# A change to a kernel

A Trainium2 kernel in Tile for eight cores. Each change is traced through the code before it is run; then its result is given, and at the end why.

## The inputs

From the reference program:

~~~python
D_MODEL = 1024
BATCH = 1
SEQ = 1024
DEPTH = 2
CTX_LEN = 256
GRID_W = 64
BLOCK = 128
WINDOW = 128
ROPE_BASE = 10000.0
EPS = 1e-6
NEG_INF = -1e30
H_A = 8
HKV_A = 2
G_A = H_A // HKV_A
HD_A = 64
SCALE_A = HD_A ** -0.5
H_B = 8
Q_LORA = 384
KV_LORA = 256
NOPE_B = 64
ROPE_B = 32
V_B = 64
SCALE_B = (NOPE_B + ROPE_B) ** -0.5
W_C = 512
CONV_K = 3
W_BRANCH = 512
IN_SIZES = (H_A * HD_A, HKV_A * HD_A, HKV_A * HD_A, W_BRANCH,
            Q_LORA, KV_LORA, ROPE_B, W_BRANCH,
            W_C, W_C, W_C, W_BRANCH,
            D_MODEL, D_MODEL, D_MODEL)
D_IN = sum(IN_SIZES)
kernel_name = "hybrid_gated_branch_diffusion_trunk"
_drawn_inputs = setup_float32
def setup_float32(seed: int = 0) -> dict:
    key = jax.random.key(0)
    ks = jax.random.split(key, 17)
    f32 = jnp.float32
    def nrm(k, shape, scale):
        return jax.random.normal(k, shape, f32) * scale
    return {
        "x": nrm(ks[0], (BATCH, SEQ, D_MODEL), 1.0),
        "c": nrm(ks[1], (BATCH, D_MODEL), 1.0),
        "ctx": nrm(ks[2], (BATCH, CTX_LEN, D_MODEL), 1.0),
        "c_ctx": nrm(ks[3], (D_MODEL,), 1.0),
        "w_mod": nrm(ks[4], (DEPTH, D_MODEL, 3 * D_MODEL), 0.5 * D_MODEL ** -0.5),
        "b_mod": nrm(ks[5], (DEPTH, 3 * D_MODEL), 0.01),
        "g_pre": 1.0 + nrm(ks[6], (DEPTH, D_MODEL), 0.05),
        "g_post": 1.0 + nrm(ks[7], (DEPTH, D_MODEL), 0.05),
        "w_in": nrm(ks[8], (DEPTH, D_MODEL, D_IN), D_MODEL ** -0.5),
        "sink": nrm(ks[9], (DEPTH, H_A), 1.0),
        "g_qa": 1.0 + nrm(ks[10], (DEPTH, Q_LORA), 0.05),
        "w_qb": nrm(ks[11], (DEPTH, Q_LORA, H_B * (NOPE_B + ROPE_B)), Q_LORA ** -0.5),
        "g_kva": 1.0 + nrm(ks[12], (DEPTH, KV_LORA), 0.05),
        "w_kvb": nrm(ks[13], (DEPTH, KV_LORA, H_B * (NOPE_B + V_B)), KV_LORA ** -0.5),
        "conv_w": nrm(ks[14], (DEPTH, CONV_K, W_C), CONV_K ** -0.5),
        "w_branch": nrm(ks[15], (DEPTH, 3, W_BRANCH, D_MODEL), W_BRANCH ** -0.5),
        "w_o": nrm(ks[16], (DEPTH, D_MODEL, D_MODEL), D_MODEL ** -0.5),
    }
def setup_float32(seed=0):
    import zlib
    import numpy as np
    out = dict(_drawn_inputs(seed))
    spreads = {}
    factors = {'b_mod': 3.01, 'g_post': 2.71, 'sink': 8.0, 'g_qa': 8.0, 'g_kva': 8.0}
    for name, (base, spread) in spreads.items():
        noise = np.random.default_rng([zlib.crc32(name.encode()), seed]).standard_normal(out[name].shape)
        drawn = base * np.exp(spread * noise) if base else spread * noise
        out[name] = jnp.asarray(drawn.astype(out[name].dtype))
    for name, factor in factors.items():
        out[name] = (out[name] * factor).astype(out[name].dtype)
    return out
def setup_inputs():
    return {k: jnp.asarray(v).astype(jnp.bfloat16) for k, v in setup_float32(0).items()}
~~~

## The kernel

This version passes the check below. Parts that the changes do not touch are left out, as marked.

~~~python
import numpy as np
import ml_dtypes
import concourse.bass as bass
from concourse import mybir
from concourse.kernels.custom_comms.mesh import tile_mesh_allgather_device, tile_mesh_alltoall_device
F16 = mybir.dt.float16
BF = mybir.dt.bfloat16
F32 = mybir.dt.float32
ALU = mybir.AluOpType
ACTF = mybir.ActivationFunctionType
AX = mybir.AxisListType.X
GROUPS = [list(range(8))]
EPS = 1e-6
TK = 160
# ... lines 15 to 27 left out
def _tables():
# ... lines 29 to 44 left out
    for r in range(8):
        t = slice(r * 128, (r + 1) * 128)
        tab[r, :, 0:128] = np.tile(ca[:, t], (4, 1))
        tab[r, :, 128:256] = np.tile(sa[:, t], (4, 1))
        C = np.concatenate([np.tile(cb[:, t], (2, 1)), np.ones((32, 32))], 1)
        S = np.concatenate([np.tile(sb[:, t], (2, 1)), np.zeros((32, 32))], 1)
        tq[:, r, :] = np.concatenate([np.ones((64, TK)), C, S], 0) * sc_b
        tab[r, 0:64, 256:416] = np.concatenate([C, S], 0)
# ... lines 53 to 77 left out
    E = np.concatenate([rot, rot2, rot, rot2], 0).T.copy()
    return tab, tq, msk.astype(ml_dtypes.bfloat16), perm.astype(np.float16), E
def kernel(tc, ins, outs):
    nc = tc.nc
    V, A, P, T = nc.vector, nc.scalar, nc.gpsimd, nc.tensor
# ... lines 83 to 101 left out
    with es:
        cp = es.enter_context(tc.tile_pool(name="const", bufs=1))
        wp = es.enter_context(tc.tile_pool(name="wring", bufs=NW))
        ap = es.enter_context(tc.tile_pool(name="act", bufs=1))
        sp = es.enter_context(tc.tile_pool(name="scr", bufs=2))
        pmm = es.enter_context(tc.tile_pool(name="pmm", bufs=3, space=bass.MemoryType.PSUM))
        pS = es.enter_context(tc.tile_pool(name="pS", bufs=3, space=bass.MemoryType.PSUM))
        pT = es.enter_context(tc.tile_pool(name="pT", bufs=1, space=bass.MemoryType.PSUM))
        pY = es.enter_context(tc.tile_pool(name="pY", bufs=1, space=bass.MemoryType.PSUM))
# ... lines 111 to 149 left out
        def after(inst, name):
# ... lines 151 to 153 left out
        def wload(l, c0, n=512, gate=None):
            win = ins["w_in"][l].rearrange("(k p) c -> p k c", p=128)
            t = wtile()
            for k in (0, 2, 4, 6):
                i = dma(t[:, k:k + 2, 0:n], win[:, k:k + 2, c0:c0 + n])
                if gate is not None and k == 0:
                    after(i, gate)
            return t
        def wload_lat(l, gate=None):
# ... lines 163 to 166 left out
            if gate is not None:
                after(i, gate)
# ... lines 169 to 182 left out
        def wload_rest(l, W, gate_at, gate):
# ... lines 184 to 202 left out
            for i in range(2):
# ... lines 204 to 206 left out
                W["o"].append(t)
# ... lines 208 to 220 left out
        pt = pT.tile([128, 512], BF, name="pt", tag="T")
        T.transpose(pt[:, 0:16], crow[:], idbf[0:16, 0:16])
        cT = pt[:, 0:16]
# ... lines 224 to 229 left out
        V.tensor_copy(out=sc4[:, 0:2, :], in_=sc[:].rearrange("p (c k) -> p c k", c=2))
# ... lines 231 to 256 left out
        for (src, n, off) in ((xin, 128, 0), (cin, 32, 128)):
            pt = pT.tile([128, 8, n], BF, name="pt", tag="T")
            for k in range(8):
                T.transpose(pt[:, k, :], src[:, k * 128:(k + 1) * 128], idbf[0:n, 0:n])
            V.tensor_copy(out=xT[:, :, off:off + n], in_=pt[:])
        pt = pT.tile([128, 512], BF, name="pt", tag="T")
        T.transpose(pt[:, 0:90], vrow[:], idbf[0:90, 0:90])
        T.transpose(pt[:, 128:152], wrow[:], idbf[0:24, 0:24])
        vec = cp.tile([128, 90], F32, name="vec")
        V.tensor_copy(out=vec[:], in_=pt[:, 0:90])
        cw = cp.tile([128, 2, 3, 4], F32, name="cw")
        V.tensor_copy(out=cw[:].rearrange("p a b c -> p (a b c)"), in_=pt[:, 128:152])
# ... lines 269 to 286 left out
        def warm(n):
            ps = mmt()
            for _ in range(n):
# ... lines 290 to 303 left out
        def parts(a, b):
            r = []
            if a < 128:
                r.append((0, a, min(b, 128)))
            if b > 128:
                r.append((1, max(a, 128), b))
# ... lines 310 to 342 left out
        def lat_norm(l, mine, st):
# ... lines 344 to 357 left out
            A.copy(mine[64:128, O_KR + a:O_KR + b], ps[64:128, 0:n])
# ... lines 359 to 364 left out
        def akv_x(l, W, h, mine):
# ... lines 366 to 373 left out
            A.copy(mine[:, O_VA:O_VA + 128], ps[:, 128:256])
# ... lines 375 to 379 left out
        def akv_c(l, W, h, mine):
# ... lines 381 to 386 left out
            A.copy(mine[:, O_KA + 128:O_KA + 160], ps[:, 0:32])
            A.copy(mine[:, O_VAC:O_VAC + 32], ps[:, 32:64])
# ... lines 389 to 396 left out
        units = []
        debt = [0.0]
        def fill(us):
            debt[0] += us
            while units and (debt[0] > 0.3 * units[0][0] or units[0][0] == 0.0):
                c, f = units.pop(0)
# ... lines 403 to 441 left out
        def layer(l, W, h, mine, Wn):
            last = l == 1
            N = 128 if last else TK
# ... lines 445 to 448 left out
            def proj_units(wts, n, rhs, evac, per, cost=None):
                us = []
                box = {}
                for i, (wt, c) in enumerate(wts):
                    def f(i=i, wt=wt, c=c):
                        o = i % per
                        if o == 0:
                            box["ps"] = mmt()
                        ps = box["ps"]
# ... lines 458 to 462 left out
                    us.append((8 * n / 1950.0, f))
                return us
            G = 2 if not last else 4
# ... lines 466 to 481 left out
            units.extend(proj_units([(W["qa"], i * 128) for i in range(4)], N, h, qa_evac, G))
# ... lines 483 to 493 left out
            units.extend(zu[:2])
            units.append((0.2, qa_rot))
            units.extend(zu[2:])
            units.extend(silu_units(W["za"], szA))
            units.extend(silu_units(W["zc"], szC))
# ... lines 499 to 501 left out
            units.extend(proj_units([(W["bc"], i * 128) for i in range(4)], N, h, bz_evac, G))
            if last:
                units[12:12] = state["late0"]
# ... lines 505 to 509 left out
            units.extend(gate_units(W["ga"], tga))
# ... lines 511 to 515 left out
            A.copy(kx[64:128], rx[64:128, :, O_KR:O_KR + 128])
# ... lines 517 to 521 left out
            def kproj(r0, rn):
# ... lines 523 to 527 left out
                A.copy(kx[0:64, r0:r0 + rn, :], pv[:, :, 0:128])
                V.tensor_copy(out=kc[0:64, r0:r0 + rn, :], in_=pv[:, :, 128:160])
            def qproj(r0, rn):
# ... lines 531 to 536 left out
                if not last:
                    V.tensor_tensor(qc[:, r0:r0 + rn, :], pv[:, :, 128:160], tq[:, r0:r0 + rn, 128:160], ALU.mult)
            def vproj(v):
# ... lines 540 to 544 left out
                A.copy(v[:, 0:8, :], ps[:].rearrange("p (t d) -> p t d", t=8))
# ... lines 546 to 551 left out
            if last:
# ... lines 553 to 574 left out
            if not last:
# ... lines 576 to 592 left out
            NC = 130 if last else 164
            zz = at([128, 4, 164], "zz")
            ccs = at([128, 4, 164], "ccs")
            def cc_evac(i0, g, pv):
                A.copy(ccs[:, i0:i0 + g, 0:NC], pv)
            def uc_evac(i0, g, pv):
                V.tensor_tensor(zz[:, i0:i0 + g, 0:NC], pv, ccs[:, i0:i0 + g, 0:NC], ALU.mult)
            units.extend(proj_units([(W["cc"], i * 128) for i in range(4)], NC, hC, cc_evac, 2))
            units.extend(proj_units([(W["uc"], i * 128) for i in range(4)], NC, hC, uc_evac, 2))
            yzA, yzB, yzC = at([128, 4, TK], "yzA"), at([128, 4, TK], "yzB"), at([128, 4, TK], "yzC")
            def conv(i):
                def f():
                    cv = sp.tile([128, 164], F32, name="cv", tag="cv")
                    c1 = cv[:, 1:NC - 1]
                    V.tensor_scalar(c1, zz[:, i, 0:NC - 2], cw[:, l, 0, i:i + 1], None, ALU.mult)
                    for t in (1, 2):
                        V.scalar_tensor_tensor(c1, zz[:, i, t:NC - 2 + t], cw[:, l, t, i:i + 1], c1, ALU.mult, ALU.add)
                    P.tensor_tensor(yzC[:, i, 0:128], cv[:, 1:129], bz[:, i, 0:128], ALU.mult)
                    if not last:
                        P.tensor_tensor(yzC[:, i, 128:160], cv[:, 131:163], bz[:, i, 128:160], ALU.mult)
                return f
            if not last:
                units.append((1.6, lambda: mod_part(1)))
            gcu = gate_units(W["gc"], tgc)
            for i in range(4):
                units.extend(gcu[2 * i:2 * i + 2])
                units.append((0.0, conv(i)))
            units.extend(gate_units(W["gb"], tgb))
            mbox = {}
            def get_macc():
                if "m" not in mbox:
                    mbox["m"] = sp.tile([128, 8, TK], F32, name="macc", tag="u", bufs=1)
                return mbox["m"]
            def merge_units(bi, yz, tg, first, n):
                us = []
                box = {}
                per = 2 if n > 128 else 4
                for dt in range(8):
                    def f(dt=dt):
                        o = dt % per
                        if o == 0:
                            box["ps"] = mmt()
                        ps = box["ps"]
# ... lines 636 to 638 left out
                        if o == per - 1:
                            c0 = dt - o
                            pv = ps[:, 0:per * n].rearrange("p (i t) -> p i t", i=per)
                            ma = get_macc()[:, c0:c0 + per, 0:n]
                            if first:
                                V.scalar_tensor_tensor(ma, tg[:, c0:c0 + per, 0:n], 1.0, pv, ALU.add, ALU.mult)
                            else:
                                tmp = sp.tile([128, 4, 128], F32, name="mb", tag="mb")
                                tv = tmp[:].rearrange("p a b -> p (a b)")[:, 0:per * n].rearrange("p (i t) -> p i t", i=per)
                                V.scalar_tensor_tensor(tv, tg[:, c0:c0 + per, 0:n], 1.0, pv, ALU.add, ALU.mult)
                                V.tensor_tensor(ma, ma, tv, ALU.add)
                    us.append((4 * n / 1950.0, f))
                return us
            if last:
                units.extend(state["late"])
            units.extend(merge_units(2, yzC, tgc, True, N))
            units.append((0.0, lambda: mbox.update(done=True)))
            slow = []
            if not last:
# ... lines 658 to 717 left out
                    P.tensor_tensor(cx["og"], cx["og"], rs[:].unsqueeze(1).broadcast_to([128, 8, 32]), ALU.mult)
                    P.tensor_tensor(xT[:, :, 128:160], xT[:, :, 128:160], cx["og"], ALU.add)
                    cx["sq"] = sp.tile([128, 8, 32], BF, name="sqc", tag="sqc")
                    P.tensor_tensor(cx["sq"][:], xT[:, :, 128:160], xT[:, :, 128:160], ALU.mult)
                def c_h():
                    rs = c_rs(o1024, 8, EPS)
                    t = c_tmp()
                    P.tensor_tensor(t, xT[:, :, 128:160], rs[:].unsqueeze(1).broadcast_to([128, 8, 32]), ALU.mult)
                    P.tensor_tensor(t, t, bc(av[:, 1, :, 1]), ALU.mult)
                    cx["h"] = sp.tile([128, 8, 32], F16, name="hnc", tag="m16c", bufs=1)
                    P.tensor_tensor(cx["h"][:], t, bc(modc[:, 1, 0:8, 1]), ALU.add)
                def c_lat():
                    hh, wkv = cx["h"], Wn["kv"]
                    ps = mmt()
                    for k in range(8):
                        for i in range(2):
                            T.matmul(ps[:, i * 32:(i + 1) * 32], lhsT=wkv[:, k, i * 128:(i + 1) * 128], rhs=hh[:, k, :],
                                     start=(k == 0 and i == 0), stop=(k == 7), skip_group_check=True)
                        T.matmul(ps[:, 128:160], lhsT=Wn["kr"][:, k, :], rhs=hh[:, k, :], start=False, stop=(k == 7),
                                 skip_group_check=True)
                        T.matmul(ps[:, 64:96], lhsT=wkv[:, k, 256:384], rhs=hh[:, k, :], start=False, stop=(k == 7),
                                 skip_group_check=True)
                        T.matmul(ps[:, 96:128], lhsT=wkv[:, k, 384:512], rhs=hh[:, k, :], start=False, stop=(k == 7),
                                 skip_group_check=True)
                    lc32 = c_tmp()
                    cx["l"] = lc32
                    A.copy(lc32[:, 0:5, :], ps[:, 0:160].rearrange("p (i t) -> p i t", i=5))
                    cx["sq"] = sp.tile([128, 8, 32], BF, name="sqc", tag="sqc")
                    P.tensor_tensor(cx["sq"][:, 0:2, :], lc32[:, 0:2, :], lc32[:, 0:2, :], ALU.mult)
                    cx["R"] = sp.tile([64, TK], F32, name="R", tag="R")
                    P.tensor_copy(out=cx["R"][0:32, 0:32], in_=lc32[0:32, 4, :])
                    P.memset(cx["R"][32:64, 0:32], 0.0)
                    P.tensor_copy(out=mn[:, O_KA + 128:O_KA + 160], in_=lc32[:, 2, :])
                    P.tensor_copy(out=mn[:, O_VAC:O_VAC + 32], in_=lc32[:, 3, :])
                def c_norm():
                    lc32 = cx["l"]
                    ps = mmt()
                    T.matmul(ps[:, 0:32], lhsT=Er[:], rhs=cx["R"][:, 0:32], start=True, stop=True)
                    A.copy(mn[64:128, O_KR + 128:O_KR + 160], ps[64:128, 0:32])
                    rs = c_rs(o256, 2, EPS)
                    for i in range(2):
                        P.tensor_scalar(lc32[:, i, :], lc32[:, i, :], gkva[:, 2 + i:3 + i], None, ALU.mult)
                        P.tensor_tensor(mn[:, O_LK + i * TK + 128:O_LK + i * TK + 160], lc32[:, i, :], rs[:], ALU.mult)
                slow = [c_init, c_merge(1, yzB, tgb), c_merge(0, yzA, tga), c_out(0), c_out(1)]
            nqt = 8 if last else 10
            lpB, nmB = at([128, 10, 3], "lpB", F32), at([128, 10, 3], "nmB", F32)
            lpA, nmA = at([128, 8, 3], "lpA", F32), at([128, 8, 3], "nmA", F32)
            V.memset(lpA[:], 1.0)
            V.tensor_copy(out=nmA[:, :, 2], in_=nsink[:, 8 * l:8 * l + 8])
            acc = {}
            ysend = at([64, 8, 128], "ysend")
            yR = at([64, 8, 128], "yR")
            ysc, yRc = at([64, 8, 32], "ysc"), at([64, 8, 32], "yRc")
            vctx = at([128, 2, 128], "vctx")
            yc_cc = None if last else Gather(yRc[:], ysc[:], "yc", rearrange="R p S t -> S p R t")
            def weights(E, key, nm3, l3, n):
                tag = key[0]
                nf = sp.tile([128, 4], F32, name="nf", tag="nf" + tag)[:, 0:n]
                g = sp.tile([128, 4, 3], F32, name="g", tag="g" + tag)
                gv = g[:, 0:n, :]
                lf = sp.tile([128, 4, 3], F32, name="lf", tag="lf" + tag)[:, 0:n, :]
                V.tensor_reduce(nf, nm3, axis=AX, op=ALU.min)
                V.tensor_tensor(gv, nf.unsqueeze(2).broadcast_to([128, n, 3]), nm3, ALU.subtract)
                A.activation(gv, gv, ACTF.Exp)
                E.tensor_tensor(lf, l3, gv, ALU.mult)
                if E is V:
                    V.tensor_reduce(nf, lf, axis=AX, op=ALU.add)
                else:
                    P.tensor_tensor(nf, lf[:, :, 0], lf[:, :, 1], ALU.add)
                    P.tensor_tensor(nf, nf, lf[:, :, 2], ALU.add)
                acc[key] = (g, nf, n)
            def norm_weights(E, key):
                g, nf, n = acc[key]
                gv = g[:, 0:n, :]
                V.reciprocal(nf, nf)
                E.tensor_tensor(gv, gv, nf.unsqueeze(2).broadcast_to([128, n, 3]), ALU.mult)
                return g
            def combine(E, out, y, g, n, C):
                yv = y[:, 0:n, 0:64 * C].rearrange("p t (c d) -> p t c d", c=C)
                E.tensor_tensor(yv, yv, g[:, 0:n, 0:C].unsqueeze(3).broadcast_to([128, n, C, 64]), ALU.mult)
# ... lines 798 to 806 stand in the diff
                        if t >= 8:
                            T.matmul(S[:, 0:256], lhsT=qcf[:, (t - 8) * 128:(t - 7) * 128], rhs=kcf, start=True, stop=True)
                            return S[:, 0:256]
                        q = qxf[:, t * 128:(t + 1) * 128]
                        if c < 2:
                            T.matmul(S[:], lhsT=q, rhs=kxf[:, c * 512:(c + 1) * 512], start=True, stop=True)
                            return S[:]
                        T.matmul(S[:, 0:256], lhsT=q, rhs=kcf, start=True, stop=True)
                        return S[:, 0:256]
                    def pv(prT):
                        if c == 0:
                            box["y"] = pY.tile([128, 192], F32, name="y", tag="Y")
                        y = box["y"]
                        k0, n = (4 * c, 4 if c < 2 else 2) if t < 8 else (8, 2)
                        for j in range(n):
                            T.matmul(y[:, c * 64:(c + 1) * 64], lhsT=prT[:, j * 128:(j + 1) * 128], rhs=vB[:, k0 + j, :],
                                     start=(j == 0), stop=(j == n - 1))
# ... lines 824 to 843 stand in the diff
                else:
# ... lines 845 to 861 stand in the diff
            def open_y():
                while not last and "mod1" not in state:
                    c, f = units.pop(0)
                    f()
                state["y"] = Gather(yR[:], ysend[:], "y", rearrange="R p S t -> S p R t")
            def vctx_make():
                pt = pT.tile([128, 2, 128], F16, name="pt", tag="T")
                for kt in range(2):
                    T.transpose(pt[:, kt, :], vcT[:, kt * 4:(kt + 1) * 4, :].rearrange("p r t -> p (r t)"), id16[:])
                V.tensor_copy(out=vctx[:], in_=pt[:])
            def a_job(hh):
                kv, j, b, box = hh // 4, hh // 2, (hh % 2) * 64, {}
                def c0():
                    S = smt()
                    T.matmul(S[:, 0:384], lhsT=qAr[b:b + 64, j, :], rhs=kd[b:b + 64, kv, 0:384], start=True,
                             stop=False, skip_group_check=True)
                    T.matmul(S[:, 0:128], lhsT=id16[:], rhs=msk[:, 0:128], start=False, stop=False, skip_group_check=True)
                    T.matmul(S[:, 256:384], lhsT=id16[:], rhs=msk[:, 128:256], start=False, stop=True, skip_group_check=True)
                    return S[:, 0:384]
                def c1():
                    S = smt()
                    T.matmul(S[:, 0:256], lhsT=qAr[b:b + 64, j, :], rhs=kd[b:b + 64, kv, 384:640], start=True, stop=True)
                    return S[:, 0:256]
                def mk(c):
                    def pv(prT):
                        if c == 0:
                            box["y"] = pY.tile([128, 192], F32, name="y", tag="Y")
                        y = box["y"]
                        src, n = (vwin, 3) if c == 0 else (vctx, 2)
                        for k in range(n):
                            T.matmul(y[:, c * 64:(c + 1) * 64], lhsT=prT[:, k * 128:(k + 1) * 128],
                                     rhs=src[:, k, kv * 64:(kv + 1) * 64], start=(k == 0), stop=(k == n - 1))
                        if c == 1:
                            grp = hh // 4
                            if ("A", grp) not in acc:
                                acc["A", grp] = sp.tile([128, 4, 128], F32, name="yA", tag="yA")
                            A.copy(acc["A", grp][:, hh % 4, :], y[:, 0:128])
                    return dict(S=(c0, c1)[c], nm=nmA[:, hh, c:c + 1], lp=lpA[:, hh, c:c + 1], n=3 - c, pv=pv, after=[])
                return [mk(0), mk(1)]
            def a_w(h0, n, E):
                hs = slice(h0, h0 + n)
                weights(E, ("A", "w", h0), nmA[:, hs, :], lpA[:, hs, :], n)
            def a_mul(h0, n, E):
                g = norm_weights(E, ("A", "w", h0))
                y16 = sp.tile([128, 4, 64], F16, name="yA16", tag="yA16")
                acc["yA16", h0] = y16
                combine(E, y16[:, 0:n, :], acc["A", h0 // 4][:, h0 % 4:h0 % 4 + n, :], g, n, 2)
            def a_put(h0, n):
                y16 = acc["yA16", h0]
                pt = pT.tile([128, 512], F16, name="pt", tag="T")
                for i in range(n // 2):
                    T.transpose(pt[:, i * 128:(i + 1) * 128], y16[:, 2 * i:2 * i + 2, :].rearrange("p a d -> p (a d)"), id16[:])
                V.tensor_tensor(yzA[:, h0 // 2:(h0 + n) // 2, 0:128], pt[:, 0:64 * n].rearrange("p (i t) -> p i t", i=n // 2),
                                szA[:, h0 // 2:(h0 + n) // 2, 0:128], ALU.mult)
            def ac_job(half):
                def c0():
                    S = smt()
                    for i in range(4):
                        hh = half * 4 + i
                        b = (hh % 2) * 64
                        T.matmul(S[i * 32:(i + 1) * 32, 0:256], lhsT=qA[b:b + 64, hh // 2, 128:160],
                                 rhs=kd[b:b + 64, half, 384:640], start=True, stop=True, tile_position=(b, i * 32))
                    return S[:, 0:256]
                def pv(prT):
                    y = pY.tile([128, 192], F32, name="y", tag="Y")[:, 0:64]
                    for i in range(4):
                        for kt in range(2):
                            T.matmul(y[i * 32:(i + 1) * 32, :], lhsT=prT[:, kt * 128 + i * 32:kt * 128 + (i + 1) * 32],
                                     rhs=vctx[:, kt, half * 64:half * 64 + 64], start=(kt == 0), stop=(kt == 1),
                                     tile_position=(0, i * 32))
                    if half == 0:
                        acc["yC"] = sp.tile([128, 2, 64], F32, name="yC", tag="sqc")
                    A.copy(acc["yC"][:, half, :], y)
                return [dict(S=c0, nm=nmC[:, half, 0:1], lp=lpC[:, half, 0:1], n=2, pv=pv, after=[])]
            def ac_w():
                weights(P, ("A", "c"), nmC[:], lpC[:], 2)
            def ac_mul():
                g = norm_weights(P, ("A", "c"))
                y16 = sp.tile([128, 4, 64], F16, name="yA16", tag="yA16")
                acc["yC16"] = y16
                P.tensor_tensor(y16[:, 0:2, :], acc["yC"][:], g[:, 0:2, 0:1].broadcast_to([128, 2, 64]), ALU.mult)
            def ac_put():
                pz = pY.tile([128, 192], F32, name="y", tag="Y")
                for half in range(2):
                    for i in range(4):
                        b = (i % 2) * 64
                        T.matmul(pz[b:b + 64, half * 64 + (i // 2) * 32:half * 64 + (i // 2) * 32 + 32],
                                 lhsT=acc["yC16"][:, half, :], rhs=id16[:, i * 32:(i + 1) * 32],
                                 start=True, stop=True, tile_position=(0, b))
                V.tensor_tensor(yzA[:, :, 128:160], pz[:, 0:128].rearrange("p (i t) -> p i t", i=4), szA[:, :, 128:160], ALU.mult)
            def yzb_make():
                yRo = at([128, 4, 128], "yRo", tag="ccs")
                V.tensor_tensor(yzB[0:64, :, 0:128], yR[:, 0::2, :], szB[0:64, :, 0:128], ALU.mult)
                V.tensor_copy(out=yRo[64:128], in_=yR[:, 1::2, :])
                V.tensor_tensor(yzB[64:128, :, 0:128], yRo[64:128], szB[64:128, :, 0:128], ALU.mult)
                units.extend(merge_units(1, yzB, tgb, False, 128))
            if not last:
                nmC, lpC = at([128, 2, 3], "nmC", F32), at([128, 2, 3], "lpC", F32)
                P.memset(lpC[:, :, 1:2], 1.0)
                P.memset(lpC[:, :, 2:3], 0.0)
                for i in range(4):
                    for half in range(2):
# ... lines 964 to 991 stand in the diff
                wsum[0] -= w
            def get(i):
                return seq[i] if 0 <= i < len(seq) else None
            for i in range(-3, len(seq) + 1):
                c2, c1, c0, cm = get(i + 3), get(i + 2), get(i), get(i - 1)
                if c2 is not None:
                    c2["ps"] = c2["S"]()
                if c1 is not None:
                    S = c1["ps"]
                    V.tensor_reduce(c1["nm"], S, axis=AX, op=ALU.max, negate=True)
                    c1["pr"] = sp.tile([128, 512], F16, name="pr", tag="pr", bufs=3)
                    A.activation(c1["pr"][:, 0:S.shape[-1]], S, ACTF.Exp, bias=c1["nm"], accum_out=c1["lp"])
                if c0 is not None:
                    n = c0["n"]
                    pt = pT.tile([128, 512], F16, name="pt", tag="T")
                    for k in range(n):
                        T.transpose(pt[:, k * 128:(k + 1) * 128], c0["pr"][:, k * 128:(k + 1) * 128], id16[:])
                    c0["prT"] = sp.tile([128, 512], F16, name="prT", tag="prT", bufs=3)
                    V.tensor_copy(out=c0["prT"][:, 0:n * 128], in_=pt[:, 0:n * 128])
                    fill_pt(n / 2)
                if cm is not None:
                    cm["pv"](cm["prT"])
                    for f in cm["after"]:
                        f()
                    if c0 is not None:
                        fill_pt(n / 2)
                if slow and "done" in mbox:
# ... lines 1019 to 1025 stand in the diff
                slow.pop(0)()
            A.activation(junk0[:], ept[:, 0:1], ACTF.Abs_reciprocal_sqrt)
            m16 = at([128, 8, 128], "m16", tag="ysend")
            def merge(a, b):
                n = b - a
                for c0 in (0, 4):
                    ps = mmt()
                    for i in range(4):
                        for k in range(4):
                            T.matmul(ps[:, i * n:(i + 1) * n], lhsT=W["br"][0][:, k, (c0 + i) * 128:(c0 + i + 1) * 128],
                                     rhs=yzA[:, k, a:b], start=(k == 0), stop=(k == 3))
                    pv = ps[:, 0:4 * n].rearrange("p (i t) -> p i t", i=4)
                    tmp = sp.tile([128, 4, 128], F32, name="mb", tag="mb")
                    tv = tmp[:, :, 0:n]
                    V.scalar_tensor_tensor(tv, tga[:, c0:c0 + 4, a:b], 1.0, pv, ALU.add, ALU.mult)
                    V.tensor_tensor(m16[:, c0:c0 + 4, a:b], get_macc()[:, c0:c0 + 4, a:b], tv, ALU.add)
            if last:
                merge(0, 128)
                fin = sp.tile([128, 1024], BF, name="fin", tag="yB")
                ss = sp.tile([128, 2], F32, name="ss", tag="ss")
                po = []
                for c in range(2):
                    ps = smt()
                    for k in range(8):
                        T.matmul(ps[:], lhsT=m16[:, k, 0:128], rhs=W["o"][c][:, k, :], start=(k == 0), stop=(k == 7))
                    j_ = sp.tile([128, 512], BF, name="junk", tag="sq")
                    A.activation(j_[:], ps[:], ACTF.Square, accum_out=ss[:, c:c + 1])
                    po.append(ps)
                s1 = sp.tile([128, 1], F32, name="s1", tag="s1")
                V.tensor_tensor(s1[:], ss[:, 0:1], ss[:, 1:2], ALU.add)
                rf = sp.tile([128, 1], F32, name="rf", tag="rf")
                A.activation(rf[:], s1[:], ACTF.Abs_reciprocal_sqrt, bias=epsb[float(16 * EPS)], scale=1.0 / 1024)
                for c in range(2):
                    sl = slice(c * 512, (c + 1) * 512)
                    t = sp.tile([128, 512], F32, name="tf", tag="u", bufs=1)
                    V.scalar_tensor_tensor(t[:], po[c][:], rf[:], ggrow[:, sl], ALU.mult, ALU.mult)
                    V.tensor_tensor(fin[:, sl], t[:], xtok[:, sl], ALU.add)
                return fin
            hn = ap.tile([128, 8, TK], F16, name="h", tag="h")
            mn, lat_cc = state["mn"], state["cc"]
            def out_mm(a, b):
                n = b - a
                ogt = sp.tile([128, 8, 64], F32, name="og", tag="yA")
                og = [ogt[:, 0:4, :], ogt[:, 4:8, :]]
                sq = sp.tile([128, 8, 64], BF, name="sq", tag="sq")
                g0 = (a >= 128) * 1
                for c0 in (0, 4):
                    ps = smt() if c0 == 0 else mmt()
                    for i in range(4):
                        for k in range(8):
                            T.matmul(ps[:, i * n:(i + 1) * n], lhsT=W["o"][c0 // 4][:, k, i * 128:(i + 1) * 128],
                                     rhs=m16[:, k, a:b], start=(k == 0), stop=(k == 7))
                    pv = ps[:, 0:4 * n].rearrange("p (i t) -> p i t", i=4)
                    A.activation(sq[:, c0:c0 + 4, 0:n], pv, ACTF.Square)
                    V.tensor_tensor(og[c0 // 4], pv, gg[:, l, c0:c0 + 4, g0:g0 + 1].broadcast_to([128, 4, n]), ALU.mult)
                return og, sq
            def out_stats(a, b, sq):
                return rms_stats(sq, 8, o1024, 16 * EPS, b - a)
            def out_res(a, b, og, rs):
                n = b - a
                for c0 in (0, 4):
                    o = og[c0 // 4][:, :, 0:n]
                    V.tensor_tensor(o, o, rs[:, 0:n].unsqueeze(1).broadcast_to([128, 4, n]), ALU.mult)
                    V.tensor_tensor(xT[:, c0:c0 + 4, a:b], xT[:, c0:c0 + 4, a:b], o, ALU.add)
            H0, H1 = (0, 64), (64, 128)
            merge(*H0)
            c_res()
            merge(*H1)
            og0, sq0 = out_mm(*H0)
            rs0 = out_stats(*H0, sq0)
            c_h()
            og1, sq1 = out_mm(*H1)
            out_res(*H0, og0, rs0)
            rs1 = out_stats(*H1, sq1)
            c_lat()
            warm(2)
            rh0 = h_stats(*H0)
            out_res(*H1, og1, rs1)
            warm(2)
            rh1 = h_stats(*H1)
# ... lines 1106 to 1117 left out
            def xtok_unit(k0):
                def f():
# ... lines 1120 to 1122 left out
                    A.copy(xtok[:, k0 * 128:(k0 + 4) * 128], ps[:])
                return f
            def ggt_unit():
# ... lines 1126 to 1128 left out
                A.copy(ggT[:], ps[0:8, 0:128])
                P.tensor_tensor(ggrow[0:8, :].rearrange("p (k t) -> p k t", k=8), ggT[:].unsqueeze(1).broadcast_to([8, 8, 128]),
                                id32[0:8, 0:8].unsqueeze(2).broadcast_to([8, 8, 128]), ALU.mult)
            def ggrow_unit():
                pss = []
                for c in range(2):
                    ps = mmt()
                    T.matmul(ps[:], lhsT=ones32[0:8, :], rhs=ggrow[0:8, c * 512:(c + 1) * 512], start=True, stop=True)
                    pss.append(ps)
                for c in range(2):
                    A.copy(ggrow[:, c * 512:(c + 1) * 512], pss[c][:])
# ... lines 1140 to 1147 left out
~~~

## The check

Each version is built for the chip and then run in the instruction-level simulator with its race detector on. The run must end, and the outputs must be finite and agree with the reference within bounds. A version can fail by a data race, a semaphore race, a deadlock, NaN or inf, wrong values, a read of memory that it has not written, or a refusal by the build. The simulator fills memory that was never written with NaN and refuses most reads of bytes that still belong to an earlier tile. Tile gives a tile its slot at its first write; tiles of one tag take their slots in the order in which the code first writes them, while other ready work may be reordered; a deadlock over slots is found when the kernel is built.

## Change 1, to the kernel above

~~~diff
--- before.py
+++ after.py
@@ -798,9 +798,10 @@
                 if C == 3:
                     E.tensor_tensor(yv[:, :, 0, :], yv[:, :, 0, :], yv[:, :, 1, :], ALU.add)
                 E.tensor_tensor(out, yv[:, :, 0, :], yv[:, :, C - 1, :], ALU.add)
+            BG = ((0, 0, 4), (1, 4, 3), (2, 7, 1), (3, 8, 2))
             def b_job(t):
                 C = 3 if t < 8 else 1
-                grp, box = t // 4, {}
+                (grp, t0, _), box = next(g for g in BG if g[1] <= t < g[1] + g[2]), {}
                 def mk(c):
                     def f():
                         S = smt()
@@ -824,20 +825,19 @@
                         if c == C - 1:
                             if ("B", grp) not in acc:
                                 acc["B", grp] = sp.tile([128, 4, 192], F32, name="yB", tag="yB")
-                            A.copy(acc["B", grp][:, t % 4, 0:64 * C], y[:, 0:64 * C])
+                            A.copy(acc["B", grp][:, t - t0, 0:64 * C], y[:, 0:64 * C])
                     return dict(S=f, nm=nmB[:, t, c:c + 1], lp=lpB[:, t, c:c + 1],
                                 n=4 if (t < 8 and c < 2) else 2, pv=pv, after=[])
                 return [mk(c) for c in range(C)]
             def b_w(grp, E):
-                ts = slice(grp * 4, grp * 4 + 4)
-                weights(E, ("B", "w", grp), nmB[:, ts, :], lpB[:, ts, :], 4)
+                _, t0, n = BG[grp]
+                weights(E, ("B", "w", grp), nmB[:, t0:t0 + n, :], lpB[:, t0:t0 + n, :], n)
             def b_mul(grp, E):
-                n = 4 if grp < 2 else 2
-                ts = slice(grp * 4, grp * 4 + n)
+                n = BG[grp][2]
                 y = acc["B", grp]
                 y16 = sp.tile([128, 4, 64], F16, name="y16", tag="y16")
                 acc["y16", grp] = y16
-                if grp == 2:
+                if grp == 3:
                     rl = sp.tile([128, 2], F32, name="rl", tag="rl")
                     V.reciprocal(rl[:], lpB[:, 8:10, 0])
                     V.tensor_tensor(y16[:, 0:2, :], y[:, 0:2, 0:64], rl[:].unsqueeze(2).broadcast_to([128, 2, 64]), ALU.mult)
@@ -845,17 +845,17 @@
                     g = norm_weights(E, ("B", "w", grp))
                     combine(E, y16[:, 0:n, :], y, g, n, 3)
             def b_send(grp):
-                n = 4 if grp < 2 else 2
+                _, t0, n = BG[grp]
                 y16 = acc["y16", grp]
                 pt = pT.tile([64, 4, 128], F16, name="pt", tag="T")
                 for i in range(n):
                     T.transpose(pt[:, i, :], y16[:, i, :], id16[:])
-                if grp == 2:
+                if grp == 3:
                     V.tensor_copy(out=ysc[:], in_=pt[:, 0:2, :].rearrange("p c (r t) -> p (c r) t", r=4))
                     yc_cc.send()
                     return
-                V.tensor_copy(out=ysend[:, grp * 4:grp * 4 + 4, :], in_=pt[:])
-                if grp == 1:
+                V.tensor_copy(out=ysend[:, t0:t0 + n, :], in_=pt[:, 0:n, :])
+                if grp == 2:
                     state["y"].send()
                     if not last:
                         state["cc"] = Gather(every[:, 1:9, :], mn[:], "lat", repeat="R p f -> S p R f")
@@ -964,28 +964,43 @@
                         c = half * 4 + i
                         P.tensor_copy(out=nmC[i * 32:(i + 1) * 32, half, 1:3],
                                       in_=nsink[i * 32:(i + 1) * 32, c:c + 1].broadcast_to([32, 2]))
-                plan = b_job(8) + b_job(9) + b_job(0) + [lambda: b_mul(2, V), vctx_make] + ac_job(0) + [lambda: b_send(2)] + \
-                    ac_job(1) + b_job(1)[0:0]
-                b1 = b_job(1)
-                plan += [ac_w] + b1[0:2] + [ac_mul] + b1[2:] + a_job(0) + [ac_put]
+                order = ["b8", "b9", "b0", "c0", "c1", "b1", "a0", "b2", "a1"]
             else:
-                plan = b_job(0) + b_job(1) + [vctx_make] + a_job(0)
-            b4, b5, b6, a6, a7 = b_job(4), b_job(5), b_job(6), a_job(6), a_job(7)
-            plan += b_job(2) + a_job(1) + b_job(3) + a_job(2) + [lambda: b_w(0, P)] + b4[0:2] + [lambda: b_mul(0, P)] + b4[2:] + \
-                a_job(3) + [open_y, lambda: a_w(0, 4, P)] + b5[0:2] + [lambda: b_send(0), lambda: a_mul(0, 4, P)] + b5[2:] + \
-                a_job(4) + b6 + [lambda: a_put(0, 4)] + b_job(7) + [lambda: b_w(1, V)] + \
-                a_job(5) + [lambda: b_mul(1, V)] + a6[0:1] + [lambda: b_send(1), lambda: a_w(4, 2, P)] + a6[1:] + \
-                a7[0:1] + [lambda: a_mul(4, 2, P)] + a7[1:]
-            seq = []
-            for c in plan:
-                if isinstance(c, dict):
-                    seq.append(c)
-                else:
-                    seq[-1]["after"].append(c)
-            seq[-2]["after"].append(yzb_make)
-            wsum = [sum(c["n"] for c in seq) - (3 if last else 8)]
+                order = ["b0", "b1", "a0", "b2", "a1"]
+            order += ["b3", "a2", "b4", "b5", "a3", "b6", "b7", "a4", "a5", "a6", "a7"]
+            seq, end = [], {}
+            for name in order:
+                seq += {"a": a_job, "b": b_job, "c": ac_job}[name[0]](int(name[1])) if not (last and name[0] == "c") else []
+                end[name] = len(seq) - 1
+            def hook(name, d, f):
+                seq[end[name] + d]["after"].append(f)
+            hook("b0", 0, vctx_make)
+            if not last:
+                hook("b9", 1, lambda: b_mul(3, V))
+                hook("b9", 2, lambda: b_send(3))
+                hook("c1", 0, ac_w)
+                hook("c1", 2, ac_mul)
+                hook("c1", 4, ac_put)
+            hook("b3", 1, lambda: b_w(0, P))
+            hook("b3", 3, lambda: b_mul(0, P))
+            hook("b3", 7, lambda: b_send(0))
+            hook("a3", 1, lambda: a_w(0, 4, P))
+            hook("a3", 3, lambda: a_mul(0, 4, P))
+            hook("a3", 5, lambda: a_put(0, 4))
+            hook("b5", 0, open_y)
+            hook("b6", 1, lambda: b_w(1, P))
+            hook("b6", 2, lambda: b_mul(1, P))
+            hook("b7", 1, lambda: b_w(2, V))
+            hook("b7", 1, lambda: b_send(1))
+            hook("b7", 1, lambda: b_mul(2, V))
+            hook("b7", 2, lambda: b_send(2))
+            hook("a5", 1, lambda: a_w(4, 2, P))
+            hook("a6", 0, lambda: a_mul(4, 2, P))
+            hook("a6", 0, yzb_make)
+            hook("a7", 0, lambda: a_put(4, 2))
+            wsum = [sum(c["n"] for c in seq) - (3 if last else 6)]
             def fill_pt(w):
-                if "done" not in mbox:
+                if units:
                     fill((sum(c for c, _ in units) - debt[0]) * w / max(wsum[0], w))
                 else:
                     warm(2)
@@ -1019,7 +1034,6 @@
                     slow.pop(0)()
             a_w(6, 2, V)
             a_mul(6, 2, V)
-            a_put(4, 2)
             fill_all()
             a_put(6, 2)
             while slow:
~~~

### Trace

1. The diff in order.
 - `BG` regroups the eight x tiles from 4+4 into 4+3+1, and the context pair becomes group 3. It touches `acc["B", grp]`, tag "yB" (bufs 2, `[128,4,192]` F32).
 - The evacuation index goes from `t % 4` to `t - t0`.
 - `b_w` and `b_mul` take n from `BG`; `b_send` writes `ysend[:, t0:t0+n, :]`, and the "y" send moves from grp 1 to grp 2.
 - `plan` is replaced by `order`, `end` and `hook(name, d, f)`. This touches tags y16, yA, yA16, nfB/gB/lfB, nfA/gA/lfA, pT "T" and pY "Y".
 - The `wsum` constant becomes 6 for layer 0, and `fill_pt` tests `units`.
 - `a_put(4, 2)` moves into the loop.

2. The indices of `seq` in layer 0. b8 has C=1 and takes 0; b9 takes 1; b0 2-4; c0 5; c1 6; b1 7-9; a0 10-11; b2 12-14; a1 15-16; b3 17-19; a2 20-21; b4 22-24; a3 25-26; b5 27-29; b6 30-32; b7 33-35; a4 36-37; a5 38-39; a6 40-41; a7 42-43.
 But `order` says b3, a2, b4, b5, a3, b6. Correcting: b4 22-24, b5 25-27, a3 28-29, b6 30-32. The rest stands, and there are 44 chunks. In layer 1 there is no b8, b9 or c, so every index is 4 lower: b0 0-2, a7 38-39.

3. Is every hook in range, and where does it run? `end + d` in layer 0:
 - vctx_make 4; b_mul(3) 2; b_send(3) 3.
 - ac_w 6; ac_mul 8; ac_put 10.
 - b_w(0) 20; b_mul(0) 22; b_send(0) 26.
 - a_w(0,4) 30; a_mul 32; a_put 34.
 - open_y 27; b_w(1) 33; b_mul(1) 34.
 - b7 hooks at 36 in written order: b_w(2), b_send(1), b_mul(2). Then b_send(2) at 37.
 - a_w(4,2) 40; a_mul(4,2) and yzb_make at 41; a_put(4,2) 43.
 All are at most 43. A hook runs as `cm` at iteration index+1, after that chunk's `pv`.

4. Are the statistics written before they are read?
 - b_w(0) at 20 needs tiles 0-3, which end at 19.
 - b_w(1) at 33 needs tiles 4, 5 and 6, ending at 32. `BG[1]` is t0=4, n=3.
 - b_w(2) at 36 needs tile 7, ending at 35.
 - a_w(0,4) at 30 needs a0-a3, ending at 29.
 - a_w(4,2) at 40 needs a4 and a5, ending at 39.
 - ac_w at 6 needs c0 and c1; c1's exponent is issued three iterations before its `pv`.
 Each closes. lpB column 2 is written by chunk 2 with n=2, so all three columns exist. lpA column 2 comes from the memset and nmA column 2 from nsink.

5. Evacuation order and data: b_mul(0) at 22 reads yB group 0, evacuated at 4, 9, 14 and 19. b_mul(1) at 34 reads 24, 27 and 32. b_mul(2) at 36 reads slot 0 of group 2, evacuated at 35. b_mul(3) at 2 reads slots 0 and 1 from b8 (0) and b9 (1): t-t0 = 0, 1. `combine` uses `y[:, 0:n, 0:192]`, n=1 for group 2, so only written bytes are read.

6. Does "yB" with two slots deadlock or reuse too early? First writes: group 3 at 0, group 0 at 4, group 1 at b4's end (24), group 2 at b7's end (35).
 - Group 1 needs group 3's slot; its last reader is b_mul(3) at 2.
 - Group 2 needs group 0's slot; its last reader is b_mul(0) at 22, issued before 35.
 - Layer 1: group 0 comes later, and layer 0's group 1 was last read at 34. Layer 1's group 1 comes later too, and layer 0's group 2 was read at 36. `fin` in tag yB at the end takes group 1's slot, read by then.
 No reader comes later in the code than the write that needs its slot.

7. Tag "y16": 3 at 2, 0 at 22, 1 at 34, 2 at 36. Group 1 needs group 3's slot, read by b_send(3) at 3. Group 2 needs group 0's slot, read by b_send(0) at 26. At 36 the order b_send(1) then b_mul(2) is safe.

8. The weight tags nf/g/lf "B" have two slots. Group 0: 20 to 22. Group 1: 33 to 34. Group 2: 36, then b_mul(2) at 36. The group 3 branch uses `rl`. For "A": ac_w's key is ("A","c"), 6 to 8; (0,4) 30 to 32; (4,2) 40 to 41; then a_w(6,2) after the loop. At most two are live. `nf` shape `[:, 0:n]`, n=1 or 3: broadcasts `[128,n,3]` agree with `l3` `[128,n,3]`.

9. Tag "yA" (two slots): group 0 first written at a0's end (11), group 1 at a4's end (37). Group 0 is read by a_mul(0,4) at 32. The `og` tile at the layer's end reuses group 0's slot, and the later one group 1's after a_mul(6,2). "yA16": ac 8 to 10, (0,4) 32 to 34, (4,2) 41 to 43, and a_mul(6,2) after the loop. The third takes ac's slot, read at 10; the fourth takes (0,4)'s, read at 34.

10. Is vctx ready? vctx_make at 4 runs in iteration 5, after iteration 5's transposes. c0's `pv` (chunk 5) runs in iteration 6, so the write precedes the read. In layer 1 vctx_make is at chunk 2; a0 is chunks 6-7, and its c==1 read is at 7.

11. "yC" shares tag "sqc" with the `cx["sq"]` tiles: written at 5 and 6, read by ac_mul at 8. `slow` needs "done" from the last merge unit, whose gate tensors precede it. If slow starts after 8, order is ordinary; if earlier, each sq tile is read by a following statistics step, but the intervening lines are left out.

12. ac_put takes pY "Y" (one slot) at 10. Chunk 10 is a0's c==0, which has opened `box["y"]` in that same slot and has not finished: chunk 11 still writes `y[:, 64:128]` and copies `y[:, 0:128]`. Does `pz` therefore sit between them?
 The hook `hook("c1", 4, ac_put)` gives end["c1"]=6, so 10. Chunk 10 = a0 c0, whose `pv` writes `y = pY.tile(...)`, `bufs=1`. `pz`'s first matmul, in code order, then needs the slot, whose release waits for chunk 11's matmul and `A.copy(acc["B"...` equivalent `A.copy(acc["A", grp][...], y[:, 0:128])`. Those stand later on the same tensor queue.
 The old plan put `ac_put` after `a_job(0)`, on chunk a0 c1, index 11, where y is already copied.

13. Recounting that index: b8, b9 = 0, 1; b0 = 2, 3, 4; c0 = 5; c1 = 6; b1 = 7, 8, 9; a0 = 10, 11. So 6+4 = 10, a0's first chunk. `after` runs directly after its `pv`, so the interleave is certain in layer 0.
 Can reordering rescue it? Chunk 11's matmuls into y depend on its prT and not on pz, so a scheduler could run them first and free the slot. Chunk 11 (`c1`) writes and reads the same open y, and takes no new "Y" slot. It needs prT from `pT`, one slot, which `ac_put` does not hold. `pz`'s operands `yC16` and `id16` come from earlier. So `pz` waits on y, y waits on nothing of `pz`, and there is no cycle. b2's y at chunk 12 is first written after `pz` in code order, and `pz` is read by one vector op. The build rule lets other ready work pass a waiting slot, so this order closes as a delay.

14. Does `yzb_make` at 41 (layer 1: 37) meet unfinished "ccs" readers? In layer 0 the fills consumed by then are sum − 4.5 against `wsum` = sum − 6, so all units are drained. In layer 1 sum is 8·10 + 8·5 = 120, `wsum` starts at 117, and 114.5 is consumed. About 2.5/117 of the filler remains, at the tail of `merge_units(2)`. The `uc_evac` readers of ccs lie far earlier. The new merge units queue behind it, so `first` still writes macc first.

15. `fill_pt` with `if units` only keeps draining later units instead of warming; `fill_all()` follows the loop. `a_put(4, 2)` at 43 follows a_mul at 41. `hook("b5", 0, open_y)` comes at 27, now after b_send(0) at 26 has written ysend 0:4. Does `Gather` require creation first? Its lines are left out; the "lat" Gather takes an `mn` that later steps still write, so the read appears tied to `send()`, which follows ysend 4:7 and 7:8 at 37.

16. New operands on GpSimd: b_w(1, P) and b_mul(1, P) use lpB, g, lf, nf, yB and y16, all SBUF. The reduce and reciprocal remain on VectorE. The Trainium skill's PSUM page forbids GpSimd in PSUM, and none is touched. `pt[:, 0:n, :]` reads only transposed tiles.

17. Forecast: no certain fault is found. The riskiest access is `pz` inside the open y of a0; it closes because `A.copy(acc["A", grp][:, hh % 4, :], y[:, 0:128])` depends on nothing after `pz`. The remaining doubts are that slot wait and the early ysend write before `Gather`. A pass is expected.

Verdict before the run: it passes the check (chance of passing: 69 in 100).

### Result

The version deadlocked.

~~~text
concourse.bass_interp.DeadlockException: Deadlock detected!
Tile y_1149 (needed by I-1150, InstMatmult from kernel.py::948) is waiting for a slot of tag 'Y' of pool 'pY' (bufs=1); all of that tag's slots are held by y_1145.
Tile w_510 (needed by I-511, InstDMACopy from kernel.py::153) is waiting for a slot of tag 'w' (without tag= or offset=, a tile's tag is its name) of pool 'wring' (bufs=8); all of that tag's slots are held by w_472, w_477, w_482, w_487, w_490, w_495, w_500, w_505.
If the tiles on a line above must be live at the same time, raise bufs= for their tag or give some of them another tag.
Core 0, ins I-512, InstDMACopy from kernel.py::153 deadlocked waiting for instruction I-511, InstDMACopy from kernel.py::153 to start in instruction I-512
Core 0, ins I-513, InstDMACopy from kernel.py::153 deadlocked waiting for instruction I-512, InstDMACopy from kernel.py::153 to start in instruction I-513
Core 0, ins I-519, InstDMACopy from kernel.py::153 deadlocked waiting for instruction I-518, InstDMACopy from kernels/tile_own_3
~~~

## Trying a fix

Steps 12 and 13 found it; only the rescue by reordering fails. y_1145 is likely a0's open `box["y"]`, y_1149 is `pz`. `ac_put` must stand after chunk 11's copy, hence offset 5, where the old plan had it. No other hook takes "Y"; the `w` line likely follows.

~~~diff
--- before.py
+++ after.py
@@ -981,5 +981,5 @@
                 hook("c1", 0, ac_w)
                 hook("c1", 2, ac_mul)
-                hook("c1", 4, ac_put)
+                hook("c1", 5, ac_put)
             hook("b3", 1, lambda: b_w(0, P))
             hook("b3", 3, lambda: b_mul(0, P))
~~~

Chunk 11 closes a0's y with its `A.copy` before `pz` is first written, and b2's y at chunk 12 is written only after `pz` has been read. Index 11 is in range, and `yC16` is held one chunk longer, far from the next reuse at 32. The doubts left are whether the stalled `w` loads hide a second fault, and `open_y` now following the first write of `ysend`. Both look less likely than a pass. Chance of passing: 82 in 100.

The patched version passed the check.

The run confirms that `ac_put` after chunk 11 passes, and the `w` line went with it; the patched version was not run on a chip. It cures the fault and gives up only one chunk of the earlier placement. Offset 3, after b1's own copy, is also free by the code, so the fix's "must stand after chunk 11's copy" is too strict: `pz` must stay outside a0's open y and any other job's. The forecast's "next reuse at 32" is false: `a_mul(0, 4, P)` takes the other yA16 slot, and ac's is reused at 41.

## Why change 1 failed

The rule comes from the code and the message: a one-slot tag cannot serve a second tile whose first write stands between the first tile's accesses on one engine that issues its instructions in the order written. Before the change, `a_job(0) + [ac_put]` put `pz` after the copy that ends a0's y. Why chunk 11's matmuls did not run ahead is not printed.

On a chip. The build stops while the instructions are being ordered, so no program exists and nothing reaches a chip.

The trace in hindsight. The verdict before the run was wrong. Step 12 reached the place and asked the right question. Step 13 then dismissed it: "a scheduler could run them first and free the slot". That took permission to reorder ready work as a promise that chunk 11's matmuls would pass a blocked `pz` matmul that precedes them in the code on the same engine, so that the copy could follow. Nothing cited supports such a promise, and step 17 closed the access it named the riskiest with the same argument.

Step 2's claim that every layer 1 index is 4 lower is also false for b0, which moves only from 2-4 to 0-2; the hook positions used for layer 1 were right. Step 12's "Those stand later on the same tensor queue" holds for the matmuls only: `A.copy` runs on the Scalar engine. Step 16's "The reduce and reciprocal remain on VectorE" holds for the minimum and the reciprocal only: with `E` as `P`, `weights` forms the sum by two `P.tensor_tensor` adds. Neither caused the failure. The early ysend write in step 15 is also in the patched version, so it was no failure there.

To carry over. When hooks move between the chunks of a job whose tile stays open from one chunk to the next, check that no hook inside that interval first writes a tile of the same one-slot tag; do not count on later accesses overtaking the blocked write.
